# A change to a kernel

A Trainium2 kernel in raw Bass. Each change is traced through the code before it is run; then its result is given, and at the end why.

## The inputs

From the reference program:

~~~python
D_MODEL = 1024
BATCH = 1
SEQ = 512
DEPTH = 1
DEC_BATCH = 8
DEC_SEQ = 1
PAST_LEN = 4096
PAGE_SIZE = 128
D_MIX = D_MODEL
D_POOL = D_MIX // 4
D_CONV = D_MIX // 4
D_LRU = D_MIX // 2
D_IN = D_POOL + 2 * D_CONV + 2 * D_LRU
SPLITS = (D_POOL, D_POOL + D_CONV, D_POOL + 2 * D_CONV, D_POOL + 2 * D_CONV + D_LRU)
POOL_WINDOWS = (2, 4, 8, 16)
N_POOL_GROUPS = len(POOL_WINDOWS)
POOL_GROUP = D_POOL // N_POOL_GROUPS
POOL_BUF = max(POOL_WINDOWS) - 1
CONV_WIDTH = 31
CONV_BUF = CONV_WIDTH - 1
LRU_CONV_WIDTH = 4
LRU_BUF = LRU_CONV_WIDTH - 1
LRU_HEADS = 8
LRU_HEAD_DIM = D_LRU // LRU_HEADS
LRU_C = 8.0
N_EXPERTS = 32
TOP_K = 4
D_FF = D_MODEL
SWIGLU_ALPHA = 1.702
SWIGLU_LIMIT = 7.0
MOE_BLOCK = 128
RMS_EPS = 1e-6
LN_EPS = 1e-5
kernel_name = "hybrid_pool_conformer_rglru_moe_decoder_step"
~~~

The reference program's inputs, by name, type and shape:

~~~text
x_prompt: float32 [1, 512, 1024]
x_sample: float32 [8, 1, 1024]
state_pool: float32 [1, 8, 15, 256]
state_conv: float32 [1, 8, 30, 256]
state_lru_conv: float32 [1, 8, 3, 512]
state_lru_h: float32 [1, 8, 512]
c_prompt: float32 [1, 1024]
c_sample: float32 [8, 1024]
ada_w: float32 [1, 1024, 6144]
ada_b: float32 [1, 6144]
norm1_g: float32 [1, 1024]
w_in: float32 [1, 1024, 1792]
pool_w: float32 [1, 4, 64, 64]
pool_scale: float32 [1, 256]
conv_dw: float32 [1, 31, 256]
conv_b: float32 [1, 256]
conv_ln_g: float32 [1, 256]
conv_ln_b: float32 [1, 256]
lru_conv_w: float32 [1, 4, 512]
lru_conv_b: float32 [1, 512]
lru_wa: float32 [1, 8, 64, 64]
lru_ba: float32 [1, 512]
lru_wx: float32 [1, 8, 64, 64]
lru_bx: float32 [1, 512]
lru_lambda: float32 [1, 512]
w_out: float32 [1, 1024, 1024]
norm2_g: float32 [1, 1024]
router_w: float32 [1, 1024, 32]
router_b: float32 [1, 32]
moe_w_gate: float32 [1, 32, 1024, 1024]
moe_b_gate: float32 [1, 32, 1024]
moe_w_up: float32 [1, 32, 1024, 1024]
moe_b_up: float32 [1, 32, 1024]
moe_w_down: float32 [1, 32, 1024, 1024]
moe_b_down: float32 [1, 32, 1024]
final_g: float32 [1024]
~~~

## The kernel

This version passes the check below. Parts that the changes do not touch are left out, as marked.

~~~python
from contextlib import ExitStack
import concourse.bass as bass
from concourse import mybir
F32 = mybir.dt.float32
F32R = mybir.dt.float32r
I32 = mybir.dt.int32
U32 = mybir.dt.uint32
ALU = mybir.AluOpType
ACT = mybir.ActivationFunctionType
AX = mybir.AxisListType
P = 128
D = 1024
# ... lines 13 to 15 left out
TT = SEQ // P + 1
# ... lines 17 to 23 left out
K_PE = 3
# ... lines 25 to 51 left out
def plan_turns():
    made, turns = set(), [[] for _ in range(E + 1)]
    for s, r in enumerate(ORDER):
# ... lines 55 to 62 left out
    return [[(n,) + t for n, (c, t) in enumerate(flat) if c == s - 1] for s in range(E + 1)], [t for _, t in flat]
# ... lines 64 to 77 left out
def trunk_program(nc, x_prompt, x_sample, state_pool, state_conv, state_lru_conv, state_lru_h, c_prompt, c_sample,
# ... lines 79 to 162 left out
    (x2e, g2b, fgb, bdn, g2s, WT, diag), T0 = place(
        6 * CH * 4, ("x2e", [P, TT, D], F32), ("g2b", [P, D], F32), ("fgb", [P, D], F32), ("bdn", [E, D], F32),
        ("g2s", [NB, D], F32), ("WT", [E, TT, P], F32), ("diag", [P, TT, K_PE, P], F32))
# ... lines 166 to 169 left out
    TAIL = (TT - 1,) + tuple(range(TT - 1))
# ... lines 171 to 177 left out
    with ctx:
        psum = ctx.enter_context(nc.psum_tensor("psum", [P, 8, 512], F32))
# ... lines 180 to 222 left out
        y_a, cur_done, cur_set, units_done = sem("y_a"), sem("cur_done"), sem("cur_set"), sem("units_done")
# ... lines 224 to 228 left out
        sde_done, diag_done, rows_summed = sem("sde_done"), sem("diag_done"), sem("rows_summed")
# ... lines 230 to 294 left out
        def _(sp):
# ... lines 296 to 315 left out
            for i, w in enumerate(WIN_ORDER):
# ... lines 317 to 402 left out
            for i, t in enumerate(TAIL):
# ... lines 404 to 406 left out
            for i, t in enumerate(TAIL):
# ... lines 408 to 413 left out
        def _(g):
            n_chain = [0]
            def link(ins):
                n_chain[0] += 1
                ins.then_inc(pool_chain, 1)
                g.wait_ge(pool_chain, n_chain[0])
# ... lines 420 to 502 left out
            def scatter(s):
                unit = unit_of(ORDER[s])
                for b, w in enumerate(BLOCKS[WIDTH[s]]):
# ... lines 506 to 544 left out
        def _(act):
            ac = nc.scalar
            n_chain = [0]
            def link(ins):
                n_chain[0] += 1
                ins.then_inc(act_chain, 1)
                act.wait_ge(act_chain, n_chain[0])
# ... lines 552 to 718 left out
            ada_rows(7)
            hi(C_WOUT + 3)
            act.wait_ge(tail_ps, 1)
            act.wait_ge(o_split, 4)
            act.wait_ge(oT_done, 4)
            ac.activation(tail[0:23, 0:256], bk[0][0:23, 0:256], ACT.Copy)
            ac.activation(tail[0:38, 256:512], bk[0][0:38, 256:512], ACT.Copy)
            ac.activation(tail[0:11, 512:1024], bk[1][0:11, :], ACT.Copy)
            ac.activation(tail[0:9, 1024:1536], bk[2][0:9, :], ACT.Copy).then_inc(tail_read, 1)
            act.wait_ge(tail_read, 1)
            for dst, src in ((pool_p[0, 0], tail[0:15, 0:256]), (pool_s[0, :, PB - 1, :], tail[15:23, 0:256]),
                             (conv_p[0, 0], tail[0:30, 256:512]), (conv_s[0, :, CB - 1, :], tail[30:38, 256:512]),
                             (lruc_p[0, 0], tail[0:3, 512:1024]), (lruc_s[0, :, LB - 1, :], tail[3:11, 512:1024]),
                             (lruh_p[0], tail[0:1, 1024:1536]), (lruh_s[0], tail[1:9, 1024:1536])):
                act.dma_start(dst, src).then_inc(tail_out, 16)
            def sq2(t, n):
                r = ROWS[t]
                act.wait_ge(x2_done, 2 * t + n + 1)
                link(ac.activation(bk[1][0:r, :], x2[0:r, t, 512 * n:512 * n + 512], ACT.Square,
                                   accum_out=cols[0:r, SSQ2 + 2 * t + n:SSQ2 + 2 * t + n + 1]))
            for t in range(TT):
                r = ROWS[t]
                sq2(t, 0)
                sq2(t, 1)
                c2 = SSQ2 + 2 * t
                link(ac.activation(cols[0:r, c2:c2 + 1], cols[0:r, c2:c2 + 1], ACT.Identity,
                                   bias=cols[0:r, c2 + 1:c2 + 2]))
                ac.activation(cols[0:r, SD2 + t:SD2 + t + 1], cols[0:r, c2:c2 + 1], ACT.Sqrt, scale=1.0 / D,
                              bias=cols[0:r, EPS:EPS + 1]).then_inc(sd2_done, 1)
                act.wait_ge(h2_ready, t + 1)
                act.dma_start(h2_d[t * P:t * P + r, :], h2f[0:r, t % 2, :]).then_inc(h2_spill[t % 2], 16)
                act.wait_ge(h2T_ps, t + 1)
                if t:
                    act.wait_ge(logit_ps, t)
                ac.activation(h2T[:, :, 0:r], psum[:, 2:4, :].rearrange("p a (k r) -> p (a k) r", k=4)[:, :, 0:r],
                              ACT.Copy).then_inc(h2T_done, 1)
            act.wait_ge(exp_in, 1)
            ac.activation(wts[:, :, :], wts[:, :, :], ACT.Exp).then_inc(exp_done, 1)
            act.wait_ge(tail_out, 128)
            def gated(end, banks):
                act.wait_ge(m_used, end)
                for b, bank in enumerate(banks):
                    ac.activation(glu[:, b, 0:bank.shape[1]], bank, ACT.Gelu_apprx_sigmoid).then_inc(glu_done, 1)
            def x_low(x, rows, count):
                act.wait_ge(xt_ps, count)
                ac.activation(x[:, 0:4, 0:rows], bk[6].rearrange("p (k n) -> p k n", k=4)[:, :, 0:rows], ACT.Copy)\
                    .then_inc(xg_a, 1)
            def y_rows(s):
                act.wait_ge(m_used, down_end(s + 1))
                for b, w in enumerate(BLOCKS[WIDTH[s]]):
                    n = blocks_before(s) + b
                    if n >= Y_BUFS:
                        act.wait_ge(y_out[n % Y_BUFS], 16 * (n // Y_BUFS))
                    ac.activation(yst(n % Y_BUFS)[:, 0:8 * w], down_bank(s, b), ACT.Copy).then_inc(y_a, 1)
            def a_turned(blocks, before, q=None):
                for b, w in enumerate(blocks):
                    act.wait_ge(at_ps, before + b + 1 if q is None else q * 2 + (before + b + 1))
                    ac.activation(aT[:, b, 0:w // 16, :].rearrange("p a b -> p (a b)"), bk[T_BANKS[b]][:, 0:8 * w], ACT.Copy)\
                        .then_inc(aT_a, 1)
            act.wait_ge(tables_done, 1)
            x_low(xb, GATHERS[0][1], 1)
            for s in range(E):
                gated(gate_end(s), [bank_of(G_BANKS, s, b) for b in range(len(BLOCKS[WIDTH[s]]))])
                for n, _, rows, x in TURNS[s + 1]:
                    x_low(xt[x], rows, n + 1)
                if s:
                    y_rows(s - 1)
                a_turned(BLOCKS[WIDTH[s]], blocks_before(s))
            act.wait_ge(WT_ps, 1)
            ac.activation(WT[:, 0:4, :].rearrange("p a b -> p (a b)"), bk[0][0:E, :], ACT.Copy)
            ac.activation(WT[:, 4, :], bk[1][0:E, 0:P], ACT.Copy).then_inc(WT_done, 1)
            act.wait_ge(m_used, 12 * E)
            last = ALL_BLOCKS - 1
            act.wait_ge(y_out[last % Y_BUFS], 16 * (last // Y_BUFS))
            ac.activation(yst(last % Y_BUFS), down_bank(E - 1, 0), ACT.Copy).then_inc(y_a, 1)
            def extra(q):
                x_low(xa, P, q + (ALL_TURNS + 1))
                gated(q * 12 + (12 * E + 4), (bk[4], bk[5]))
                a_turned((64, 64), ALL_BLOCKS, q)
                act.wait_ge(m_used, q * 12 + (12 * E + 12))
                for b in range(2):
                    act.wait_ge(y_out[X_BUFS[b]], q * 16 + 16 * y_uses(X_BUFS[b]))
                    ac.activation(yst(X_BUFS[b]), bk[2 + b], ACT.Copy).then_inc(y_a, 1)
            for i, t in enumerate(TAIL):
                r = ROWS[t]
                for j in range(K_PE):
                    ac.activation(diag[0:r, i, j, 0:r], ident[0:r, 0:r], ACT.Copy, scale=wts[0:r, t, j:j + 1])\
                        .then_inc(diag_done, 1)
            extras(act, extra)
            for i, t in enumerate(TAIL):
                r = ROWS[t]
                act.wait_ge(acc_done, i + 1)
                link(ac.activation(sq_e[0:r, :], acc[0:r, i % 2, :], ACT.Square,
                                   accum_out=cols[0:r, SSQ + i:SSQ + i + 1]))
                ac.activation(cols[0:r, RSTD + i:RSTD + i + 1], cols[0:r, SSQ + i:SSQ + i + 1], ACT.Sqrt,
                              scale=1.0 / D, bias=cols[0:r, EPS:EPS + 1]).then_inc(sde_done, 1)
            act.wait_ge(tail_out, 128)
        @block.vector
        def _(dve):
            v = nc.vector
            n_chain = [0]
            def mark(ins):
                n_chain[0] += 1
                ins.then_inc(dve_chain, 1)
                return n_chain[0]
            def link(ins):
                dve.wait_ge(dve_chain, mark(ins))
            def lo(c):
                dve.wait_ge(hi_done, split_no(c) + 1)
                v.tensor_tensor(w_lo[:, SLOT[c], :], raw[:, SLOT[c], :], hi_slot(c).bitcast(F32),
                                ALU.subtract).then_inc(lo_done, 1)
            def constants():
                u, w1, w2, w3 = (cols[:, SP8 + 4 * i:SP8 + 4 * i + 4] for i in (1, 2, 3, 0))
                link(v.tensor_scalar(w1, u, 2.0, None, ALU.add))
                link(v.reciprocal(w1, w1))
                link(v.tensor_tensor(u, u, w1, ALU.mult))
                link(v.tensor_tensor(w1, u, u, ALU.mult))
                link(v.tensor_scalar(w2, w1, 1.0 / 13, 1.0 / 11, ALU.mult, ALU.add))
                for kk in (9, 7, 5, 3, 1):
                    link(v.tensor_tensor(w2, w2, w1, ALU.mult))
                    link(v.tensor_scalar(w2, w2, 1.0 / kk, None, ALU.add))
                link(v.tensor_tensor(u, u, w2, ALU.mult))
                link(v.tensor_scalar(w2, prmT[:, 77:78 + 24:8], -1.0, 0.0, ALU.mult, ALU.max))
                link(v.scalar_tensor_tensor(w3, u, 2.0, w2, ALU.mult, ALU.add))
                link(v.tensor_scalar(sp_m4, w3, -4.0, None, ALU.mult))
                link(v.tensor_scalar(sp_2, w3, 2.0, None, ALU.mult))
                link(v.tensor_scalar(half_ba, prmT[:, 75:76 + 24:8], 0.5, None, ALU.mult))
                v.tensor_scalar(half_bx, prmT[:, 76:77 + 24:8], 0.5, None, ALU.mult).then_inc(lru_cols, 1)
                for m in range(2):
                    link(v.tensor_scalar(rc16[:, m, :], iota1[:, 0:16], cols[:, WCOL + 2 + m:WCOL + 3 + m], None, ALU.min))
                    link(v.reciprocal(rc16[:, m, :], rc16[:, m, :]))
            dve.wait_ge(silu_done, 1)
            v.tensor_tensor(c_all[:, :], c_all[:, :], modA[0:NC, 0:D], ALU.mult).then_inc(cT_ps, 1)
            dve.wait_ge(cT_ps, 2)
            src = bk[4][:, 0:KC * NC].rearrange("p (k c) -> p k c", k=KC)
            v.tensor_copy(cT[:, :, :], src).then_inc(cT_done, 1)
            dve.wait_ge(ss1_done, 1)
            link(v.reciprocal(cols[:, RSTD:RSTD + TT], cols[:, RSTD:RSTD + TT]))
            for t in range(TT):
                r = ROWS[t]
                v.tensor_scalar(x1[0:r, t, :], x1[0:r, t, :], cols[0:r, RSTD + t:RSTD + t + 1], None, ALU.mult)\
                    .then_inc(xn_done, 1)
            dve.wait_ge(prm_done, 1)
            constants()
            dve.wait_ge(modT_ps, 1)
            link(v.tensor_copy(mT[:, :, :], bk[2][:, 0:16 * NC].rearrange("p (a c) -> p a c", a=16)))
            link(v.tensor_scalar(mT[:, 8:16, :], mT[:, 8:16, :], 1.0, None, ALU.add))
            v.tensor_tensor(mT[:, 8:16, :], mT[:, 8:16, :], prmT[:, N1G:N1G + 8].unsqueeze(2).to_broadcast([P, 8, NC]),
                            ALU.mult).then_inc(modT_done, 1)
            dve.wait_ge(modT_done, 1)
            dve.wait_ge(xs_ps, 1)
            link(v.tensor_tensor(hs[:, :, :], bk[5][:, 0:KC * NB].rearrange("p (k b) -> p k b", k=KC),
                                 mT[:, 8:16, 0:NB], ALU.mult))
            link(v.tensor_tensor(hs[:, :, :], hs[:, :, :], mT[:, 0:8, 0:NB], ALU.add))
            link(v.tensor_copy(hT_hi[:, :, SEQ:TOK], hs[:, :, :]))
            link(v.tensor_tensor(hT_lo[:, :, SEQ:TOK], hs[:, :, :], hT_hi[:, :, SEQ:TOK].bitcast(F32), ALU.subtract))
            for k in range(KC):
                dve.wait_ge(h1_act, k + 1)
                link(v.tensor_copy(hT_hi[:, k, 0:SEQ], hf[:, k % 2, 0:SEQ]))
                v.tensor_tensor(hT_lo[:, k, 0:SEQ], hf[:, k % 2, 0:SEQ], hT_hi[:, k, 0:SEQ].bitcast(F32),
                                ALU.subtract).then_inc(hT_done, 1)
            lo(C_WIN)
            dve.wait_ge(hT_done, KC)
            v.tensor_tensor(wdiag[:, :, :, :, :].rearrange("p m g j c -> p (m g j) c"),
                            bk[6][:, 128:192].unsqueeze(2).to_broadcast([P, 64, 32]),
                            id4[:, :].unsqueeze(1).to_broadcast([P, 64, 32]), ALU.mult).then_inc(wdiag_done, 1)
            for i in range(1, 4):
                lo(C_WIN + i)
            def short_conv(m):
                dve.wait_ge(z_ev, (5, 6, 11, 12)[m])
                o = W[:, m % 2, :]
                S = sT_lru[:, m, :].rearrange("p (b r) -> p b r", b=NB)
# ... lines 891 to 1017 left out
            split_conv()
            after_root(2)
            lru_out(2)
            scale_rows(4)
            after_root(3)
            lru_out(3)
            scale_rows(5)
            split_pool()
            for i in range(WOUT):
                lo(C_WOUT + i)
            dve.wait_ge(x2_loaded, 32)
            dve.wait_ge(bc_loaded, 16 * BC_LOADS)
            for t in range(TT):
                r = ROWS[t]
                A2, sh2, g1 = (A2b, sh2b, g1b) if t < TT - 1 else (A2s, sh2s, g1s)
                hf2 = h2f[0:r, t % 2, :]
                if t >= 2:
                    dve.wait_ge(h2T_ps, t - 1)
                    dve.wait_ge(h2_spill[t % 2], 16 * (t // 2))
                wo_wait(dve, t)
                if t == TT - 1:
                    dve.wait_ge(rs_loaded, 80)
                for n in range(2):
                    q = slice(512 * n, 512 * n + 512)
                    if t < TT - 1:
                        link(v.tensor_tensor(hf2[:, q], bk[WO_BANK[t % 2] + n][0:r, :], g1[0:r, q], ALU.mult))
                    else:
                        for j in (2 * n, 2 * n + 1):
                            q4 = slice(256 * j, 256 * j + 256)
                            link(v.tensor_tensor(hf2[:, q4], bk[WO_BANK[0]][32 * j:32 * j + NB, 0:256], g1[0:r, q4],
                                                 ALU.mult))
                    v.tensor_tensor(x2[0:r, t, q], x2[0:r, t, q], hf2[:, q], ALU.add).then_inc(x2_done, 1)
                dve.wait_ge(x2_done, 2 * t + 2)
                sd = cols[0:r, SD2 + t:SD2 + t + 1]
                dve.wait_ge(sd2_done, t + 1)
                link(v.reciprocal(sd, sd))
                link(v.scalar_tensor_tensor(hf2, x2[0:r, t, :], sd, A2[0:r, :], ALU.mult, ALU.mult))
                v.tensor_tensor(hf2, hf2, sh2[0:r, :], ALU.add).then_inc(h2_ready, 1)
                if t == 1:
                    dve.wait_ge(bias_loaded, 128)
                    link(v.tensor_scalar(bias_raw[:, 1, :], bias_raw[:, 1, :], 1.0, None, ALU.add))
                    link(v.tensor_copy(btab[:, :, :], bias_raw[:, :, :]))
                    for q in (slice(E, 2 * E), slice(3 * E, 4 * E)):
                        link(v.tensor_tensor(btab[q, :, :], bias_raw[q, :, :], btab[q, :, :].bitcast(F32), ALU.subtract))
            dve.wait_ge(h2_ready, TT)
            link(v.memset(logit[:, :, :], 0.0))
            dve.wait_ge(logit_ps, TT)
            for t in range(TT):
                r = ROWS[t]
                link(v.tensor_tensor(logit[0:r, t, :], bk[0][0:r, E * t:E * t + E], rbb[0:r, :], ALU.add))
            for t in range(TT):
                link(v.max(v8[:, t, :], logit[:, t, :]))
                link(v.max_index(i8[:, t, :], v8[:, t, :], logit[:, t, :]))
            link(v.tensor_tensor(wts[:, :, :], v8[:, :, 0:K], v8[:, :, 0:1].to_broadcast([P, TT, K]), ALU.subtract))
            v.tensor_copy(i8f[:, :, :], i8[:, :, :]).then_inc(exp_in, 1)
            dve.wait_ge(exp_in, 1)
            link(v.tensor_tensor(hot[:, :, :, :], iota0[:, 0:E].unsqueeze(1).unsqueeze(1).to_broadcast([P, TT, K, E]),
                                 i8f[:, :, 0:K].unsqueeze(3).to_broadcast([P, TT, K, E]), ALU.is_equal))
            link(v.tensor_reduce(mask[:, :, :], hot[:, :, :, :].rearrange("p t j e -> p t e j"), AX.X, ALU.add))
            v.tensor_scalar(mask[:, TT - 1, :], mask[:, TT - 1, :], tri[:, NB:NB + 1], None, ALU.mult)\
                .then_inc(pp_done, 1)
            cnt, xe, base_, lowa, higha, cap, tmp, over_ = (smallE[:, i, :] for i in range(8))
            dve.wait_ge(pp_done, 2)
            link(v.tensor_copy(cnt, bk[5][:, TT * E:TT * E + E]))
            link(v.scalar_tensor_tensor(kcol[:, :], bk[5][0:E, 256:257], 32.0, kcol0[:, :], ALU.mult, ALU.add))
            link(v.scalar_tensor_tensor(krow[:, :], cnt[0:E, :], 32.0, krow0[:, :], ALU.mult, ALU.add))
            v.tensor_scalar(over[:, :], krow[:, :], kcol[:, 0:1], None, ALU.is_lt).then_inc(keys_done, 1)
            link(v.tensor_scalar(under[:, :], krow[:, :], kcol[:, 0:1], None, ALU.is_gt))
            link(v.tensor_reduce(rankc[:, :], under[:, :], AX.X, ALU.add))
            v.tensor_scalar(onehot[:, :], iota0[0:E, 0:E], rankc[:, 0:1], None, ALU.is_equal).then_inc(keys_done, 1)
            link(v.scalar_tensor_tensor(pp[:, :, :], bk[5][:, 0:TT * E].rearrange("p (t e) -> p t e", t=TT), 1.0,
                                        mask[:, :, :], ALU.add, ALU.mult))
            dve.wait_ge(ranks_ps, 1)
            rank = bk[4][:, 0:E]
            link(v.tensor_scalar(tmp, rank, -12.0, 0.0, ALU.add, ALU.min))
            link(v.scalar_tensor_tensor(lowa, rank, 16.0, tmp, ALU.add, ALU.add))
            for r in (4.0, 3.0):
                link(v.tensor_scalar(tmp, rank, r, -2.0, ALU.is_lt, ALU.mult))
                link(v.tensor_tensor(lowa, lowa, tmp, ALU.add))
            link(v.tensor_scalar(lowa, lowa, 64.0, None, ALU.mult))
# ... lines 1098 to 1104 stand in the diff
                link(v.scalar_tensor_tensor(xe, over_, float(P * b), xe, ALU.is_gt, ALU.add))
            link(v.tensor_tensor_scan(base_, ones[:, 0:E], xe, 0.0, ALU.mult, ALU.add))
            link(v.tensor_copy(task_i[:, N_AT:N_AT + 1], base_[0:1, E - 1:E]))
            bx = lambda x: x.unsqueeze(1).to_broadcast([P, XTRA, E])
            iq = iota1[:, 0:XTRA].unsqueeze(2).to_broadcast([P, XTRA, E])
            link(v.tensor_tensor(xsel2[:, :, :], bx(base_), iq, ALU.is_ge))
            link(v.tensor_tensor(base_, base_, xe, ALU.subtract))
            link(v.tensor_scalar(higha, base_, float(P), float(MAIN * P), ALU.mult, ALU.add))
            link(v.tensor_tensor(higha, higha, lowa, ALU.subtract))
            link(v.tensor_tensor(higha, higha, cap, ALU.subtract))
            bc = lambda x: x.unsqueeze(1).to_broadcast([P, TT, E])
            link(v.tensor_tensor(rowm[:, :, :], pp[:, :, :], bc(cap), ALU.is_gt))
            link(v.tensor_tensor(rowm[:, :, :], rowm[:, :, :], bc(higha), ALU.mult))
            link(v.tensor_tensor(rowm[:, :, :], rowm[:, :, :], bc(lowa), ALU.add))
            link(v.scalar_tensor_tensor(rowm[:, :, :], pp[:, :, :], -1.0, rowm[:, :, :], ALU.add, ALU.add))
            link(v.tensor_tensor(hotr[:, :, :, :], hot[:, :, :, :],
                                 rowm[:, :, :].unsqueeze(2).to_broadcast([P, TT, K, E]), ALU.mult))
            link(v.tensor_reduce(choice[:, :, :], hotr[:, :, :, :], AX.X, ALU.add))
            link(v.tensor_copy(rows_i[:, :, :], choice[:, :, :]))
            link(v.tensor_scalar(task_n[:, :, :], rows_i[:, :, :], 7, None, ALU.arith_shift_right))
            link(v.tensor_copy(task_f[:, :, :], task_n[:, :, :]))
            link(v.scalar_tensor_tensor(slot1[:, :, :], task_f[:, :, :], float(-P), choice[:, :, :], ALU.mult, ALU.add))
            link(v.tensor_scalar(slot1[:, :, :], slot1[:, :, :], 1.0, None, ALU.add))
            flat = lambda x: x[:, :, :].rearrange("p t j -> p (t j)").unsqueeze(2)
            link(v.tensor_tensor(slot_hot[:, :, :], iota1[:, :].unsqueeze(1).to_broadcast([P, TT * K, P]),
                                 flat(slot1).to_broadcast([P, TT * K, P]), ALU.is_equal))
            link(v.tensor_tensor(task_hot[:, :, :], iota0[:, :].unsqueeze(1).to_broadcast([P, TT * K, COLS]),
                                 flat(task_f).to_broadcast([P, TT * K, COLS]), ALU.is_equal))
            v.tensor_tensor(task_hot[:, :, :], task_hot[:, :, :],
                            flat(tokv).to_broadcast([P, TT * K, COLS]), ALU.mult).then_inc(slots_done, 1)
            link(v.tensor_tensor(xsel[:, :, :], bx(base_), iq, ALU.is_lt))
            link(v.tensor_tensor(xsel[:, :, :], xsel[:, :, :], xsel2[:, :, :], ALU.mult))
            link(v.tensor_tensor(xsel[:, :, :], xsel[:, :, :], bx(iota0[:, 0:E]), ALU.mult))
            link(v.tensor_reduce(etab[:, E:E + XTRA], xsel[:, :, :], AX.X, ALU.add))
            dve.wait_ge(ids_ps, 1)
            link(v.tensor_copy(etab[:, 0:E], bk[6][:, 0:E]))
            link(v.tensor_copy(task_i[:, 0:E + XTRA], etab[0:1, :]))
            dve.wait_ge(exp_done, 1)
            total = choice[:, :, 0:1]
            link(v.tensor_reduce(total.rearrange("p t a -> p (t a)"), wts[:, :, :], AX.X, ALU.add))
            link(v.reciprocal(total, total))
            link(v.tensor_tensor(wts[:, :, :], wts[:, :, :], total.to_broadcast([P, TT, K]), ALU.mult))
            for t in range(TT):
                w4 = tmpE4[:, :, :]
                link(v.tensor_tensor(w4, hot[:, t, :, :], wts[:, t, :].unsqueeze(2).to_broadcast([P, K, E]), ALU.mult))
                link(v.tensor_reduce(wfull[:, t, :], w4.rearrange("p j e -> p e j"), AX.X, ALU.add))
            dve.wait_ge(idx_ps, 1)
            found = bk[3][:, 0:COLS]
            link(v.tensor_scalar(idx_f[:, :], found, 0.0, 16384.0, ALU.is_equal, ALU.mult))
            link(v.scalar_tensor_tensor(idx_f[:, :], found, -1.0, idx_f[:, :], ALU.add, ALU.add))
            link(v.tensor_copy(sidx[:, :], idx_f[:, :]))
            dve.wait_ge(x2_spill, 16 * TT)
            dve.wait_ge(h2_spill[0], 48)
            dve.wait_ge(h2_spill[1], 32)
            v.tensor_scalar(gidx[:, :], sidx[:, :], 2, None, ALU.arith_shift_right).then_inc(tables_done, 1)
            dve.wait_ge(tables_done, 1)
            for h in range(2):
                for a in range(2):
                    link(v.tensor_scalar(sunit[64 * h:64 * h + 64, :, a], idx_f[64 * a:64 * a + 64, :], 2.0, float(h),
                                         ALU.mult, ALU.add))
            for a in range(2):
                for q in range(4):
                    link(v.tensor_scalar(qunit[32 * q:32 * q + 32, :, a], idx_f[64 * a:64 * a + 32, 0:15], 4.0, float(q),
                                         ALU.mult, ALU.add))
            v.sem_inc(units_done, 1)
            def bias_rows(col):
                v.tensor_tensor(sel[:, :], pmod[:, :], col.to_broadcast([P, P]), ALU.is_equal).then_inc(sel_done, 1)
            def clipped(end, banks):
                dve.wait_ge(m_used, end)
                for b, bank in enumerate(banks):
                    v.tensor_scalar(act_t[:, b, 0:bank.shape[1]], bank, 8.0, -6.0, ALU.min, ALU.max).then_inc(u_done, 1)
            def activate(blocks, before, q=None):
                for b, w in enumerate(blocks):
                    dve.wait_ge(u_done, before + b + 1 if q is None else q * 2 + (before + b + 1))
                    dve.wait_ge(glu_done, before + b + 1 if q is None else q * 2 + (before + b + 1))
                    v.scalar_tensor_tensor(act_t[:, b, 0:8 * w], glu[:, b, 0:8 * w], GLU_MAX, act_t[:, b, 0:8 * w],
                                           ALU.min, ALU.mult).then_inc(act_done, 1)
            def x_high(x, rows, count):
                dve.wait_ge(xt_ps, count)
                v.tensor_copy(x[:, 4:KC, 0:rows], bk[7].rearrange("p (k n) -> p k n", k=4)[:, :, 0:rows]).then_inc(xg_d, 1)
# ... lines 1185 to 1202 left out
            def combine(i, t):
# ... lines 1204 to 1210 left out
                link(v.scalar_tensor_tensor(two(A), two(yrow[i][0:r, K_PE, :]), wts[0:r, t, K_PE:K_PE + 1],
                                            psum[0:r, b:b + 2, :], ALU.mult, ALU.add))
                for j in range(K_PE + 1, K):
# ... lines 1214 to 1223 left out
            for i, t in enumerate(TAIL):
                combine(i, t)
                if i:
                    finish(i - 1, TAIL[i - 1])
            finish(TT - 1, TAIL[TT - 1])
        @block.tensor
        def _(pe):
# ... lines 1231 to 1525 left out
            def down(outs, widths, slot0, full):
                for j in range(4):
                    slot = (slot0 + j) % NBUF
                    pe.wait_ge(m_full[slot], full(j))
                    for size in (64, 32)[::(1, -1)[j % 2]]:
                        for kk in range(2):
                            k = 2 * j + kk
                            for b, (out, w) in enumerate(zip(outs, widths)):
                                n = w // 16
                                if w == size:
                                    last = products(out, w, aT[:, b, k % n, w * (k // n):w * (k // n) + w],
                                                    buf(slot)[:, D * kk:D * kk + D], k == 0, k == KC - 1)
                    last.then_inc(m_used, 1)
            def turn_act(widths):
                for b, w in enumerate(widths):
                    for j in range(w // 16):
                        last = turn(bk[T_BANKS[b]][:, P * j:P * j + P], act_t[:, b, 256 * (j // 2) + j % 2:256 * (j // 2) + 256:2], P)
                    last.then_inc(at_ps, 1)
            def parts_of(s):
                w, at_ = WIDTH[s], 64 * (unit_of(ORDER[s]) % 2)
                if w == 2:
                    return [(xa, at_)]
                return [(xb, 0), (xb, 64), (xc, 0)][:len(BLOCKS[w])]
            def full_at(c0):
                return lambda j: 16 * ((c0 + j) // NBUF + 1)
            turn_rows(0, GATHERS[0][1], 16, None, None)
            for s in range(E):
                c0, widths, before = first_chunk(s), BLOCKS[WIDTH[s]], blocks_before(s)
                pe.wait_ge(sel_done, s + 1)
                pe.wait_ge(xg_a, turns_before(s))
                pe.wait_ge(xg_d, turns_before(s))
                if s >= 3:
                    pe.wait_ge(y_a, blocks_before(s - 2))
                project(0, [bank_of(G_BANKS, s, b) for b in range(len(widths))], widths, parts_of(s), c0, full_at(c0))
                if s >= 2:
                    pe.wait_ge(y_a, blocks_before(s - 1))
                if s:
                    pe.wait_ge(aT_a, before)
                project(1, [bank_of(U_BANKS, s, b) for b in range(len(widths))], widths, parts_of(s), c0 + 4, full_at(c0 + 4))
                for n, _, rows, _ in TURNS[s + 1]:
                    turn_rows(n % 2, rows, 16 * (n // 2 + 1), before if before else None, n)
                if s:
                    pe.wait_ge(glu_done, before + len(widths))
                    down([down_bank(s - 1, b) for b in range(len(BLOCKS[WIDTH[s - 1]]))], BLOCKS[WIDTH[s - 1]],
                         c0 + 8, full_at(c0 + 8))
                pe.wait_ge(act_done, before + len(widths))
                pe.wait_ge(xg_a, turns_before(s + 1))
                pe.wait_ge(xg_d, turns_before(s + 1))
                turn_act(widths)
            for t in range(TT):
                out = bk[0][0:E, t * P:t * P + P] if t < 4 else bk[1][0:E, 0:P]
                last = turn(out, wfull[:, t, :], P)
            last.then_inc(WT_ps, 1)
            pe.wait_ge(y_a, ALL_BLOCKS - 1)
            pe.wait_ge(aT_a, ALL_BLOCKS)
            c0 = first_chunk(E)
            down([down_bank(E - 1, 0)], (64,), c0, full_at(c0))
            def extra(q):
                def full(c):
                    def count(j):
                        slot = (12 + c + j) % NBUF
                        return q * 16 + 16 * (-(-(12 * E - slot) // NBUF) + 1)
                    return count
                pe.wait_ge(y_a, q * 2 + ALL_BLOCKS)
                turn_rows(0, P, q * 16 + 16 * (len(range(0, ALL_TURNS, 2)) + 1), q * 2 + ALL_BLOCKS, q + ALL_TURNS)
                pe.wait_ge(xg_a, q + (ALL_TURNS + 1))
                pe.wait_ge(xg_d, q + (ALL_TURNS + 1))
                pe.wait_ge(sel_done, q + (E + 1))
                both = [(xa, 0), (xa, 64)]
                project(0, (bk[4], bk[5]), (64, 64), both, 12, full(0))
                project(1, (bk[0], bk[1]), (64, 64), both, 16, full(4))
                pe.wait_ge(act_done, q * 2 + (ALL_BLOCKS + 2))
                turn_act((64, 64))
                pe.wait_ge(aT_a, q * 2 + (ALL_BLOCKS + 2))
                down((bk[2], bk[3]), (64, 64), 20, full(8))
            pe.wait_ge(WT_done, 1)
            extras(pe, extra)
            def tail_out_banks(i):
                return [bk[2 * (i % 4) + n][0:ROWS[TAIL[i]], :] for n in range(2)]
            def bias_sums(i):
                t = TAIL[i]
                for n in range(2):
                    mm(tail_out_banks(i)[n], WT[:, t, 0:ROWS[t]], bdn[:, 512 * n:512 * n + 512], start=True, stop=False)
            pe.wait_ge(e_loaded, 16 * (TT + 4))
            pe.wait_ge(y_a, ALL_BLOCKS)
            for i in range(4):
                bias_sums(i)
            pe.wait_ge(diag_done, K_PE * TT)
            for i, t in enumerate(TAIL):
                r = ROWS[t]
                if i == 4:
                    pe.wait_ge(acc_done, 1)
                    bias_sums(i)
                pe.wait_ge(fetched[i], 16)
                for n in range(2):
                    for j in range(K_PE):
                        last = mm(tail_out_banks(i)[n], diag[0:r, i, j, 0:r], yrow[i][0:r, j, 512 * n:512 * n + 512],
                                  start=False, stop=(j == K_PE - 1))
                last.then_inc(yb_ps, 1)
_INS = ["x_prompt", "x_sample", "state_pool", "state_conv", "state_lru_conv", "state_lru_h", "c_prompt", "c_sample",
        "ada_w", "ada_b", "norm1_g", "w_in", "pool_w", "pool_scale", "conv_dw", "conv_b", "conv_ln_g", "conv_ln_b",
        "lru_conv_w", "lru_conv_b", "lru_wa", "lru_ba", "lru_wx", "lru_bx", "lru_lambda", "w_out", "norm2_g",
        "router_w", "router_b", "moe_w_gate", "moe_b_gate", "moe_w_up", "moe_b_up", "moe_w_down", "moe_b_down",
        "final_g"]
_OUTS = [(1, SEQ, D), (NB, 1, D), (1, 1, PB, D_POOL), (1, 1, CB, D_CONV), (1, 1, LB, D_LRU), (1, 1, D_LRU),
         (1, NB, PB, D_POOL), (1, NB, CB, D_CONV), (1, NB, LB, D_LRU), (1, NB, D_LRU)]
def kernel(**inputs):
    import numpy as np
    import concourse.bacc as bacc
    from concourse.bass_utils import run_bass_kernel_spmd
    nc = bacc.Bacc("TRN2", target_bir_lowering=False, num_devices=1)
    arrays, args = {}, []
    for name in _INS:
        a = np.ascontiguousarray(inputs[name])
        arrays[f"in_{name}"] = a
        args.append(nc.dram_tensor(f"in_{name}", a.shape, F32, kind="ExternalInput").ap())
    for i, shape in enumerate(_OUTS):
        args.append(nc.dram_tensor(f"out_{i}", shape, F32, kind="ExternalOutput").ap())
    trunk_program(nc, *args)
    r = run_bass_kernel_spmd(nc, [arrays], core_ids=[0])
    return tuple(r.results[0][f"out_{i}"] for i in range(len(_OUTS)))
~~~

## The check

Each version is built for the chip and then run in the instruction-level simulator with its race detector on. The run must end, and the outputs must be finite and agree with the reference within bounds. A version can fail by a data race, a semaphore race, a deadlock, NaN or inf, wrong values, a read of memory that it has not written, or a refusal by the build. The simulator fills memory that was never written with NaN and refuses most reads of bytes that still belong to an earlier tile.

## Change 1, to the kernel above

~~~diff
--- before.py
+++ after.py
@@ -1098,7 +1098,7 @@
             link(v.tensor_scalar(cap, rank, 2.0, 2.0, ALU.is_ge, ALU.mult))
             for r in (4.0, 8.0, 12.0):
                 link(v.scalar_tensor_tensor(cap, rank, r, cap, ALU.is_lt, ALU.add))
-            link(v.tensor_scalar(cap, cap, 32.0, None, ALU.mult))
+            link(v.tensor_scalar(cap, cap, 32.0, -20.0, ALU.mult, ALU.add))
             link(v.tensor_tensor(over_, cnt, cap, ALU.subtract))
             link(v.tensor_scalar(xe, over_, 0.0, None, ALU.is_gt))
             for b in range(1, 4):
~~~

### Trace

1. There is one hunk with one line. `cap` (a 32-column slice of `smallE`) changes from 32·c to 32·c − 20. The instruction stays one `tensor_scalar` on VectorE inside `link`. It touches no bank, tag, shape or semaphore count directly. The readers of `cap` are `over_`, `higha` and the `is_gt` test in `rowm`.

2. Legality: the new operands are two immediates with `ALU.mult, ALU.add`. The same form stands in `v.tensor_scalar(higha, base_, float(P), float(MAIN * P), ALU.mult, ALU.add)`. The Trainium skill's page on VectorE scalar operands says that an immediate is fp32, so integers this small are exact. `link` makes VectorE wait on `dve_chain` after the instruction, and the next line reads `cap` only after that wait. The write and read are ordered.

3. Values of `cap`: the seed is 2 for rank ≥ 2, and one is added for each of rank < 4, < 8 and < 12.
   - Ranks 0 and 1 give c = 3: 96 becomes 76.
   - Ranks 2 and 3 give c = 5: 160 becomes 140.
   - Ranks 4 to 7 give c = 4: 128 becomes 108.
   - Ranks 8 to 11 give c = 3: 96 becomes 76.
   - Ranks 12 to 31 give c = 2: 64 becomes 44.
   
   All stay positive.

4. Do main rows still land in their own space? `lowa` is 64·(rank + 16 + min(rank − 12, 0) − corrections). Rank 0 starts at 0, rank 1 at 128, rank 2 at 256, rank 3 at 512, rank 4 at 768, rank 11 at 26·64 = 1664, rank 12 at 1792 and rank 31 at 47·64 = 3008. A row with pp ≤ cap goes to lowa + pp − 1. For rank 12 that is at most 1792 + 43, below 1856 where rank 13 starts. A smaller cap only leaves tail slots empty.

5. Does the overflow place agree with the smaller cap? `higha` = 128·base + 128·MAIN − lowa − cap, and `rowm` = (pp > cap)·higha + lowa + pp − 1. For pp = cap + 1 this is 128·(MAIN + base). The first overflow row takes slot 0 of the extra task whatever cap is. For rank 12 with 50 rows, rows 45 to 50 take slots 0 to 5. No row is lost or doubled.

6. Is the extra count consistent? `over_` = cnt − cap; `xe` adds one for over > 0, then for over > 128, 256 and 384. An expert can hold at most 512 + 8 = 520 rows. With cap 76 the excess is 444, which needs four tasks, and four are countable. The scan makes `base_` inclusive, and its last value goes to `task_i[:, N_AT:N_AT + 1]`. `xsel` and `xsel2` fill `etab[:, E:E + XTRA]` from the same `base_`. Everything downstream of cap moves together.

7. Empty slots: `idx_f` becomes 16384 − 1 where `found` equals 0. That path already serves experts with fewer rows than their block. The DMA lines that use these indices are left out; the number of empty slots changes, not their kind.

8. Do the static streams depend on cap? Block widths come from `WIDTH` and `BLOCKS`, and waits such as `act.wait_ge(y_out[last % Y_BUFS], 16 * (last // Y_BUFS))` are fixed at build. Main-loop waits and increments are unchanged.

9. Extra trips: for q = 0 PE waits `xg_a` for ALL_TURNS + 1, for q = 1 ALL_TURNS + 2; `x_low` and `x_high` each add one per trip. `m_used` moves by 12 (4 for each of three projections), matching `q * 12`. `at_ps`, `aT_a` and `y_a` move by two per trip. A middle trip such as q = 4 follows the same arithmetic. The body of `extras` is left out.

10. Could the extra count exceed XTRA? Total rows are 520·4 = 2080; main capacity falls from 2688 to 2048, so at least one extra is certain. Under the old caps 32 experts of 65 rows would already need 20 extras, since 32·65 = 2080. Under the new caps more experts can overflow, but the value of XTRA and the actual counts are not printed. If XTRA were exceeded, `etab` and `task_hot` would have no column for the last tasks and rows would be lost. The printed lines show no such excess.

11. Weighing: the arithmetic sends more rows to extra tasks and stays self-consistent. The riskiest access is the greater number of extra tasks against XTRA and COLS. The placement itself is closed by `link(v.tensor_tensor(higha, higha, cap, ALU.subtract))`, which uses the same cap. The forecast is a pass with more work, the fallback being wrong values from lost rows.

Verdict before the run: it passes the check (chance of passing: 70 in 100).

### Result

The version failed with a data race.

~~~text
PsumBankConflict: PSUM bank conflict (core 0): Activation READ(psum) and the earlier PE WRITE(psum) both use PSUM bank 2, partitions 0-31, and nothing orders them: the earlier instruction is PE instruction #7019 and engine Activation is only synchronized with PE instructions through #7016.
Prior Instruction I-10637 :  PE Matmult out=[dt.float32@psum_set+1024:[[4096, 128], [1, 512]]] in=[dt.float32@bdn_176_set:[[1024, 32], [1, 512]], dt.float32@WT_178_set:[[640, 32], [1, 128]]] start_tensor_calc=True stop_tensor_calc=False tile_size=(32, 128) tile_position=(0, 0) 
Current Instruction I-3483 : ACT Activation wait:S[y_out1]>=R[Activation_tmp_3480] out=[dt.float32@yst_a_160_set+512:[[1536, 128], [1, 512]]] in=[dt.float32@psum_set+1024:[[4096, 128], [1, 512]], 0, 1, 0] func=ActivationFunctionType.Copy  update:S[y_a]++1
~~~

## Trying a fix

The earlier party is PE #7019, the matmul of `bdn` and `WT` into bank 2: `bias_sums(1)`, since `tail_out_banks(1)` starts at `2 * (1 % 4)`. The later one is ACT's `ac.activation(yst(X_BUFS[b]), bk[2 + b], ACT.Copy)` with b = 0. That copy waits for `m_used`, so it knows PE only through #7016, evidently the last `down` product. Before the bias sums PE waits only for `y_a` at `ALL_BLOCKS`, which the main blocks already satisfy; trip q raises it to `q * 2 + ALL_BLOCKS + 2`. The next trip's entry wait protects earlier trips, and nothing protects the last. The smaller `cap` forces at least one trip. PE must wait for both copies of every trip. The end of PE's `extra` has `q`, so it needs no run-time total, and it also covers bank 3.

~~~diff
--- before.py
+++ after.py
@@ -1599,4 +1599,5 @@
                 pe.wait_ge(aT_a, q * 2 + (ALL_BLOCKS + 2))
                 down((bk[2], bk[3]), (64, 64), 20, full(8))
+                pe.wait_ge(y_a, q * 2 + (ALL_BLOCKS + 2))
             pe.wait_ge(WT_done, 1)
             extras(pe, extra)
~~~

PE leaves each trip only after ACT has read banks 2 and 3, so no bias sum can precede those reads. ACT's copies need the twelve `m_used` counts, already issued by PE, and earlier output buffers to drain, so no cycle of waits is visible. With no trip the old wait still serves. The remaining risk is a second fault in the left-out loads, scatters or `extras` body that the first one hid. Chance of passing: 82 in 100.

The patched version passed the check.

The pass bears out that PE lacked a wait for both copies of the last trip; the added wait is the only line that differs, and the patched version was not run on a chip. It cures the fault and keeps all of change 1. It gives up the overlap of `bias_sums(0)`, on banks 0 and 1, with the last trip's copies. The cause's "waits only for `y_a`" is false: `pe.wait_ge(e_loaded, 16 * (TT + 4))` stands there too. What raises `e_loaded` is in lines left out, but the message shows that it does not order this pair. No other printed place needs mending.

## Why change 1 failed

The rule is that a constant `wait_ge` proves nothing about increments above its value. Before the change, `pe.wait_ge(y_a, ALL_BLOCKS)` sufficed as long as no trip ran; that the old caps gave none on this input is likely, not shown.

The Trainium skill's PSUM page says that a TensorE write against a ScalarE read of one bank and quadrant raises an error and corrupts data, so a run on a chip would go wrong if the two overlap; the bias write could also replace the sums.

The trace in hindsight. Step 9 is where the check fell short. It checked `xg_a`, `m_used`, `at_ps`, `aT_a` and `y_a` inside the trips and stopped there, though its own "by two per trip" makes the constant after the loop stale after one trip. `diag_done` could not help: ScalarE issued all diagonals before `extras(act, extra)`, and PE waited on it only after the four `bias_sums`. `act.wait_ge(acc_done, i + 1)` comes too late.

Step 8 checked that waits are fixed at build but not whether a fixed value still covers a runtime number of trips.

Step 10's "at least one extra is certain" holds by its arithmetic: the old capacity is 2·96 + 2·160 + 4·128 + 4·96 + 20·64 = 2688, and 20 less for each of 32 experts is 2048, under 2080 rows. That certainty should have led to the code after the loop. Step 11 therefore named the wrong risk, XTRA and COLS. The patched version passed with the new caps in place, so the risk that it named did not show on this input.

To carry over. When a data change makes a runtime-counted loop run more trips, check the first write to each PSUM bank after the loop: a wait on a constant that the loop's own increments pass does not by itself cover the last trip's readers.
